# A change to a kernel

A Trainium2 kernel in raw Bass. Each change is traced through the code before it is run; then its result is given, and at the end why.

## The inputs

From the reference program:

~~~python
D_MODEL = 1024
BATCH = 1
SEQ = 512
DEPTH = 2
GRID_W = 64
CTX_LEN = 256
EPS = 1e-6
F_GROUPS = 4
F_GROUP_DIM = D_MODEL // 16
F_WIDTH = F_GROUPS * F_GROUP_DIM
M_HEADS = 4
M_HEAD_DIM = 3 * D_MODEL // 32
M_WIDTH = M_HEADS * M_HEAD_DIM
M_CHUNK = 64
K_CONV = 5
A_HEADS = 4
A_NOPE = 64
A_ROPE = 32
A_V = 3 * D_MODEL // 32
A_WIDTH = A_HEADS * A_V
Q_LORA = D_MODEL // 4
KV_LORA = D_MODEL // 8
Q_BLOCK = 128
ROPE_THETA = 10000.0
MLP_HIDDEN = 4 * D_MODEL
IN_WIDTHS = (F_WIDTH, M_WIDTH, M_WIDTH, M_WIDTH, M_WIDTH, 4 * M_HEADS, Q_LORA, KV_LORA, A_ROPE)
IN_WIDTH = F_WIDTH + 4 * M_WIDTH + 4 * M_HEADS + Q_LORA + KV_LORA + A_ROPE
MIX_WIDTH = F_WIDTH + M_WIDTH + A_WIDTH
HEAD_DIM = 64
A_Q_HEADS = 8
A_KV_HEADS = 2
B_GROUPS = ((128, 1), (512, 4), (2048, 16))
B_HEADS = 4
N_B = len(B_GROUPS)
D_FF = 4 * D_MODEL
A_Q_W = A_Q_HEADS * HEAD_DIM
A_KV_W = A_KV_HEADS * HEAD_DIM
B_W = B_HEADS * HEAD_DIM
IN_W = sum(IN_SIZES)
_drawn_inputs = setup_inputs
def setup_inputs(seed=0):
    out = dict(first_inputs(seed))
    for name, value in second_inputs(seed + 1).items():
        if name != "x":
            out[name + "_2"] = value
    return out
def setup_inputs(seed=0):
    import zlib
    import numpy as np
    out = dict(_drawn_inputs(seed))
    spreads = {}
    factors = {'g_norm1': 8.0,
     'g_norm2': 4.667,
     'g_mlstm': 8.0,
     'g_q_norm': 8.0,
     'g_kv_norm': 8.0,
     'g_final': 3.007,
     'g_mix_2': 4.308,
     'q_norm_a_2': 8.0,
     'k_norm_a_2': 8.0,
     'q_norm_b_2': 8.0,
     'k_norm_b_2': 8.0}
    for name, (base, spread) in spreads.items():
        noise = np.random.default_rng([zlib.crc32(name.encode()), seed]).standard_normal(out[name].shape)
        drawn = base * np.exp(spread * noise) if base else spread * noise
        out[name] = __import__('jax').numpy.asarray(drawn.astype(out[name].dtype))
    for name, factor in factors.items():
        out[name] = (out[name] * factor).astype(out[name].dtype)
    return out
~~~

## The kernel

This version passes the check below. Parts that the changes do not touch are left out, as marked.

~~~python
from contextlib import ExitStack, contextmanager
import concourse.bass as bass
from concourse import mybir
P = 128
D = 1024
KC = D // P
S = 512
C = 256
T_ALL = S + C
NT = S // P
NTC = T_ALL // P
EPS = 1e-6
MH, MD = 4, 96
NOPE, ROPE, AV = 64, 32, 96
# ... lines 15 to 20 left out
PCOLS = 128
NEG = -1e30
PB, PG1, PG2, PGQ, PGKV, PBI, PBF, PCONV, PGM = 0, 48, 56, 64, 66, 67, 68, 69, 109
PQA, PKA, PQB = 64, 65, 66
MODT = 24
MASK_COLS = 2 * 448 + 2 * P
MOD_FIRST, MOD_RING = 6, 3
MOD_EARLY, MOD_NORM, MOD_FOLD = 14, 4, 6
# ... lines 29 to 45 left out
    def next(self, key, k=1):
        self.count[key] = self.count.get(key, 0) + k
        return self._value(key)
# ... lines 49 to 70 left out
def program(nc, io, per_pass):
    with ExitStack() as ctx:
        def sb(name, shape, dt=F32):
            return ctx.enter_context(nc.sbuf_tensor(name, shape, dt))
        def sem(name):
            return ctx.enter_context(nc.semaphore(name))
# ... lines 77 to 87 left out
        prm = sb("prm", [P, PCOLS])
# ... lines 89 to 101 left out
        def area(off, *shape, parts=P):
            n = 1
            for s in shape:
                n *= s
            assert off + n <= ARENA, (off, shape)
            v = arena[0:parts, off:off + n]
            if len(shape) == 2:
                v = v.rearrange("p (a b) -> p a b", b=shape[1])
            if len(shape) == 3:
                v = v.rearrange("p (a b c) -> p a b c", b=shape[1], c=shape[2])
            return v
# ... lines 113 to 117 left out
        job_dve = sem("job_for_dve")
        pair_free = [sem(f"pair_free{i}") for i in range(4)]
# ... lines 120 to 124 left out
        const_in = {n: sem(f"const_in_{n}") for n in ("start", "fourier", "mla", "gqa", "dilated", "mask", "prm")}
# ... lines 126 to 128 left out
        act_pool = sem("act_pool")
# ... lines 130 to 138 left out
        decay_free = sem("decay_free")
        negm_in = sem("negm_rows_spread")
        negm_out = sem("negm_rows_out")
# ... lines 142 to 147 stand in the diff
        mla_scores = sem("mla_scores_for_max")
        mla_shift = sem("mla_shift_ready")
        mla_by_key = sem("mla_scores_by_key")
# ... lines 151 to 251 left out
        a_kr, a_ks = a_p[0], a_p[1]
        q_hi, q_lo, q_32 = ([v[0:96, h, :] for h in range(MH)] for v in (h_hi, h_lo, H32))
        k_hi, k_lo, k_32 = ([v[0:96, MH + h, :] for h in range(MH)] for v in (h_hi, h_lo, H32))
# ... lines 255 to 261 stand in the diff
        B0 = 2 * P + 2 * S
        g_qh, g_ql = u6_hi[:, 0:4, :], u6_lo[:, 0:4, :]
        g_kh, g_kl = u6_hi[:, 4, :], u6_lo[:, 4, :]
        g_nm, g_sel = u6_hi[:, 5, :], u6_lo[:, 5, 0:P]
        g_va = [area(B0 + i * S, NT, P) for i in range(2)]
        GR0 = B0 + 2 * S
        g_sq = [area(GR0 + i * S, S) for i in range(2)]
        g_qg = [area(GR0 + (2 + i) * S, S) for i in range(2)]
# ... lines 270 to 275 stand in the diff
        g_y = [area(GR0 + (7 + i) * S, S) for i in range(2)]
        d_v = area(B0, 3 * NT, 2, 192)
        d_mask = area(B0 + 3 * NT * 384, MASK_COLS)
        R0 = B0 + 3 * NT * 384 + MASK_COLS
        r_sq = [area(R0 + i * S, S) for i in range(2)]
        r_qg = [area(R0 + (2 + i) * S, S) for i in range(2)]
        r_r = [area(R0 + (4 + i) * S, S) for i in range(2)]
        r_qc = [area(R0 + (6 + i) * S, S) for i in range(2)]
# ... lines 284 to 289 stand in the diff
        d_mx = [mxg[:, 8 * i:8 * i + 8].rearrange("p (a b) -> p a b", b=2) for i in range(3)]
        gate = [area(i * KC * S, KC, S) for i in range(2)]
        mx_f = [area(2 * KC * S + i * S, S) for i in range(4)]
# ... lines 293 to 302 left out
        def bank(b):
            return pp[b // 2][:, (b % 2) * S:(b % 2 + 1) * S]
# ... lines 305 to 327 left out
        def dil_mask(n):
            at, k = ((0, 448), (448, 448), (896, P), (896 + P, P))[n]
            m = d_mask[:, at:at + k].unsqueeze(1)
# ... lines 331 to 364 left out
        def decay_parts(j, d, ctx_q):
            cols, diag = spans(j, d, ctx_q)
# ... lines 367 to 379 left out
        def _(sp):
            t = Tally(sp, "sp", per_pass)
            def mod_tile(ti, slot):
                sp.dma_start(mod_first[slot].rearrange("p a b -> p (a b)"), io["modw"][ti]).then_inc(mod_in[slot], 16)
# ... lines 384 to 390 left out
            for slot in range(2):
                sp.wait_ge(w_lo_done, t.next(w_lo_done))
                sp.dma_start(raw[slot][:], io["wt"][slot]).then_inc(raw_in[slot], 16)
# ... lines 394 to 401 left out
            with t.loop(n_tiles // 2 - 1, "tiles") as i:
                for slot in range(2):
                    sp.wait_ge(w_lo_done, t.next(w_lo_done))
                    sp.dma_start(raw[slot][:], io["wt"][i * 2 + (2 + slot)]).then_inc(raw_in[slot], 16)
            for slot in range(2):
                sp.wait_ge(raw_in[slot], 16 * (n_tiles // 2))
# ... lines 408 to 411 left out
        def _(pe):
# ... lines 413 to 423 left out
            def take_pair(p):
                pe.wait_ge(pair_free[p], t.next(pair_free[p]))
            def pair_read(p):
                pe.wait_ge(pair_free[p], t.now(pair_free[p], 1))
            def tile():
                slot = t.tile % 2
                t.tile += 1
                pe.wait_ge(w_lo_done, t.next("w_pe") + 2)
                return w_hi[slot], w_lo[slot]
# ... lines 433 to 455 left out
            def shift_products(w, p, k):
                for c in range(2):
                    cols = slice(k * 256 + c * P, k * 256 + (c + 1) * P)
# ... lines 459 to 508 left out
            def first_mod():
                pe.wait_ge(dve_pe, t.next(dve_pe))
                rows = (pp[0], pp[1], pp[0], pp[2])
                def folded(f):
                    pe.wait_ge(fold_done, f + 1)
                    for c in range(2):
                        for v in range(2):
                            at = S + (MODT - MOD_FOLD + f) * 4 + c * 2 + v
# ... lines 517 to 530 left out
            def mod_row(ti, slot, out):
                pe.wait_ge(mod_in[slot], t.next(mod_in[slot], 16))
# ... lines 533 to 535 left out
            def turn(g, rows, blocks):
                pe.wait_ge(rows_in, t.next(rows_in))
                for c in range(blocks):
                    at = S + 16 * g + 2 * c
# ... lines 540 to 568 left out
            def first_down(w, n):
# ... lines 570 to 581 left out
                for c in range(2):
                    part(c, (3,)).then_inc(job_dve, 1)
# ... lines 584 to 617 left out
            def fourier(n):
# ... lines 619 to 639 left out
                for c in range(2):
                    cols = [slice(c * 256 + a * P, c * 256 + (a + 1) * P) for a in range(2)]
# ... lines 642 to 648 left out
            def mlstm(n):
# ... lines 650 to 658 left out
                for p, src in ((0, gi), (1, ga)):
# ... lines 660 to 662 left out
                    mm.then_inc(job_dve if p == 0 else job_act, 1)
                pair_read(3)
                for i, p in enumerate((2, 3, 0)):
                    take_pair(p)
                    for a in range(2):
                        for c in range(3):
                            at = 384 * a + P * c
# ... lines 670 to 676 left out
                def turn_output(p):
# ... lines 678 to 682 left out
                    mm.then_inc(job_dve, 1)
                project()
                for h in range(MH):
# ... lines 686 to 702 left out
                    for j in range(NTC):
# ... lines 704 to 707 left out
                        for d in range(2):
                            pe.wait_ge(weighted, t.next(weighted))
                            for lo, hi in spans(j, d, ctx_q)[0]:
                                for at in range(lo, hi, P):
                                    i = at // P
                                    col = i * 97 if i < NT else S + (i - NT) * 97
# ... lines 714 to 725 left out
            def mla(n):
# ... lines 727 to 748 left out
                def keys(i, p):
                    at = 2 * MH * P + i * P
                    plain_job(p, [(pp[p][:, a:b], a_hw[:, at:at + P], a_ckv[:, a:b], True, True)
                                  for a, b in segments(T_ALL)], job_act)
                def values(i, p):
                    at = 2 * MH * P + MH * NOPE
# ... lines 755 to 769 left out
                def by_key(s):
                    h, c = s // NTC, s % NTC
                    take_pair(s % 2)
                    cols = segments(S if c < NT else n)
# ... lines 774 to 822 left out
                take_pair(2)
# ... lines 824 to 832 left out
                def part(c, heads):
                    for h in heads:
                        for i, (a, b) in enumerate(passes(w, U)):
# ... lines 836 to 841 left out
                for c in range(3):
                    take_pair(c)
                    part(c, range(3))
                pe.wait_ge(mla_y, t.next(mla_y))
                for c in range(3):
                    part(c, (3,)).then_inc(job_dve, 1)
                take_pair(3)
                part(3, range(MH)).then_inc(tile_used, 1)
                w = tile()
                for c in range(4):
                    feature_job(w, MH, 96, c * P, P, 512, U, n, c, tile_used if c == 3 else job_dve)
            def bank_product(w, c0, width, slot, signal, k_wait=None):
                take_pair(slot)
                for k in range(KC):
                    if k_wait:
                        k_wait(k)
                    for i, (a, b) in enumerate(passes(w, H)):
# ... lines 859 to 870 stand in the diff
                        take_pair(1)
                    for k in ks:
                        for n, (a, b) in enumerate(passes(w, H)):
                            mm = pe.matmul(bank(1), a[:, k * 256 + P:(k + 1) * 256], b[:, k, 0:S],
                                           start=(k == 0 and n == 0), stop=(k == KC - 1 and n == 2))
                    return mm
                def turned():
                    take_pair(1)
                    for c in range(NT):
                        mm = pe.transpose(bank(1)[:, c * P:(c + 1) * P], g_vt[:, c * P:(c + 1) * P], ident[:])
                    mm.then_inc(job_act, 1)
                def maxima(j, part=range(NT)):
# ... lines 883 to 885 left out
                    for i in part:
                        pe.wait_ge(max_done, t.next(max_done))
                        for n in range(len(halves[0][0])):
                            for kv in range(2):
                                q, k = halves[kv][0][n]
                                mm = pe.matmul(bank(4 + 2 * (i % 2) + kv), q[:, i * P:(i + 1) * P], k,
                                               start=(n == 0), stop=(n == len(halves[0][0]) - 1))
                        mm.then_inc(max_scores, 1)
                def scores(s):
# ... lines 895 to 897 left out
                    for n in range(len(halves[0][0])):
                        for kv in range(2):
                            q, k = halves[kv][0][n]
                            pe.matmul(bank(2 * (s % 2) + kv), k[:, c * P:(c + 1) * P], q, start=(n == 0), stop=False)
                    if s == 0:
                        pe.wait_ge(maxt_sb, t.next(maxt_sb))
                    for kv in range(2):
                        nm, sel = halves[kv][1]
                        mm = pe.matmul(bank(2 * (s % 2) + kv), sel, nm, start=False, stop=True)
                    mm.then_inc(st_ready, 1)
                def outputs(s):
# ... lines 909 to 912 left out
                    for kv in range(2):
                        mm = pe.matmul(bank(4 + 2 * (j % 2) + kv), g_va[kv][:, c, :], g_p[s % 3][:, kv, :],
                                       start=(c == 0), stop=(c == NT - 1))
                    mm.then_inc(st_used, 1)
                take_pair(0)
                take_pair(1)
                raw_first_jobs(tile(), (bank(0), bank(1)), S, False, tail_places(S), 2, (job_dve, tile_used), layer == 2)
# ... lines 920 to 941 stand in the diff
                turned()
                maxima(2, late)
# ... lines 944 to 947 left out
                for i in range(NT):
                    mm = pe.transpose(bank(2)[0:8, i * P:(i + 1) * P], g_mx[:, i, :], ident[:])
# ... lines 950 to 958 left out
            def dilated():
                pe.wait_ge(const_in["dilated"], t.next("dilated", 16))
                def take_unit(b):
                    if b == 0:
                        pe.wait_ge(dl_unit_free, t.next(dl_unit_free))
                    else:
                        take_pair(2)
                        take_pair(3)
                def scores(n, b, by_key):
# ... lines 968 to 973 left out
                    for at, width, c, w in dil_blocks(n):
                        for fixed, window in ((hi[0], hi[1]), (lo[0], hi[1]), (hi[0], lo[1])):
                            for hh in range(2):
                                rows = slice(64 * hh, 64 * hh + 64)
                                mm = pe.matmul(dil_unit(b)[:, hh, at:at + width], dil_block(fixed, n, c)[rows],
# ... lines 979 to 997 left out
                def shifted(n, b):
# ... lines 999 to 1001 left out
                    for at, width, shift in parts:
                        for hh in range(2):
                            rows = slice(64 * hh, 64 * hh + 2)
                            mm = pe.matmul(dil_unit(b)[:, hh, at:at + width],
# ... lines 1006 to 1011 left out
                def outputs(pr, n):
# ... lines 1013 to 1015 left out
                    for i, (at, width, c, w) in enumerate(dil_blocks(n)):
                        for hh in range(2):
# ... lines 1018 to 1020 left out
                            mm = pe.matmul(out, v, d_p[(4 * pr + n) % 3][:, hh, at:at + width],
                                           start=(n == i == 0), stop=(n == 3), skip_group_check=True)
                    mm.then_inc(dl_used, 1)
                def values(w, i):
                    take_pair(i)
                    for a in range(2):
                        tok = slice((2 * i + a) * P, (2 * i + a + 1) * P)
                        for k in range(KC):
                            for n, (x_, w_) in enumerate(passes(H, w)):
                                mm = pe.matmul(bank(i)[:, a * 256:(a + 1) * 256], x_[:, k, tok],
# ... lines 1031 to 1033 left out
                def turned(c):
                    take_pair(c)
                    for r in range(NT):
                        mm = pe.transpose(bank(c)[:, r * P:(r + 1) * P], d_vt[c][:, r * P:(r + 1) * P], ident[:])
                    mm.then_inc(job_act, 1)
                for pr in range(2):
# ... lines 1040 to 1042 left out
                        outputs(0, 3)
                    for i in range(6):
                        if pr + i and i + 1 < 6:
# ... lines 1046 to 1052 stand in the diff
                        pe.wait_ge(st_free, t.now(st_free, 2))
                        maxima(0, 0)
                        maxima(1, 1)
# ... lines 1056 to 1098 left out
            def gates():
# ... lines 1100 to 1106 left out
                for _ in range(4):
                    w = tile()
                    for c in range(2):
# ... lines 1110 to 1116 left out
                        mm.then_inc(tile_used if c else job_dve, 1)
# ... lines 1118 to 1141 left out
        def _(act):
# ... lines 1143 to 1150 left out
            def finish(ins, *signals):
                ins.then_inc(own_act, 1)
                act.wait_ge(own_act, t.next(own_act))
                for s in signals:
                    act.sem_inc(s, 1)
            def split():
                slot = t.tile % 2
                t.tile += 1
                act.wait_ge(raw_in[slot], t.next(raw_in[slot], 16))
                act.wait_ge(tile_used, t.next("split"))
                act.activation(w_hi[slot][:], raw[slot][:], ACT.Copy).then_inc(w_hi_done, 1)
            def job(last=False, ahead=0):
                if last:
                    act.wait_ge(tile_used, t.now("split", 1 - ahead))
                else:
                    act.wait_ge(job_act, t.next(job_act))
            def rsqrt_mean(out, psum, width, p, to=act_dve):
                finish(act.activation(out, psum, ACT.Ln, bias=eps[0:out.shape[0], 0:1], scale=1.0 / width),
                       *([pair_free[p]] if p is not None else []))
                act.activation(out, out, ACT.Exp, scale=-0.5).then_inc(to, 1)
            def exp_table():
                act.preload_act_table_set("natural_log_exp_and_others")
            def load_mod(layer, slots, i, s, slot=None):
                slot = s if slot is None else slot
                act.dma_start(slots[slot].rearrange("p a b -> p (a b)"),
                              io["modw"][i * len(slots) + (layer * MODT + s)]).then_inc(mod_in[slot], 16)
            def first_mod():
                act.dma_start(prm[:], io["prm"][0]).then_inc(const_in["prm"], 16)
# ... lines 1179 to 1181 left out
                act.activation(cact[:], cvec, ACT.Exp, scale=-1.0).then_inc(act_dve, 1)
# ... lines 1183 to 1216 left out
            def raw_square(j, n, p, double=False):
# ... lines 1218 to 1222 left out
                act.activation(n_sq[j % 2][:, 0:n], x[:, j, 0:n], ACT.Square).then_inc(act_pool if j < KC - 1 else last_sq, 1)
# ... lines 1224 to 1227 left out
            def raw_norm(n, which, places, r, ring, first=None, early=None, double=False):
# ... lines 1229 to 1233 left out
                if double:
                    act.activation(n_r[:, 0:S], r[:, 0:S], ACT.Exp, scale=-1.0).then_inc(act_dve, 1)
                    act.activation(first_root, halves(r[:, 0:S]), ACT.Exp, scale=-0.5)
                    act.wait_ge(dve_act, t.next(dve_act))
                    act.activation(n_r[:, 0:S], n_r[:, 0:S], ACT.Ln, bias=eps[:, 0:1], scale=1.0 / D).then_inc(act_dve, 1)
                    act.wait_ge(dve_act, t.next(dve_act))
                act.activation(r[:, 0:n], r[:, 0:n], ACT.Exp, scale=-0.5).then_inc(act_dve, 1)
# ... lines 1241 to 1254 left out
            def norm(n, which):
# ... lines 1256 to 1258 left out
                act.activation(n_r[:, 0:n], n_r[:, 0:n], ACT.Exp, scale=-0.5).then_inc(act_dve, 1)
# ... lines 1260 to 1265 left out
            def mlp(n, layer):
# ... lines 1267 to 1269 left out
                def group(i, last, first=False):
# ... lines 1271 to 1273 left out
                    for half in range(2):
# ... lines 1275 to 1284 left out
                        for c in range(2):
# ... lines 1286 to 1289 left out
                            act.activation(u_hi[:, 2 * half + c, 0:n], m_r[c][:, 0:n], ACT.Square).then_inc(hid_hi, 1)
# ... lines 1291 to 1304 left out
                if layer < 3:
                    act.dma_start(prm[:], io["prm"][layer + 1]).then_inc(const_in["prm"], 16)
# ... lines 1307 to 1429 left out
            def mla(n, layer):
# ... lines 1431 to 1449 left out
                ins.then_inc(act_pool, 1)
# ... lines 1451 to 1492 left out
                for h in range(2):
                    ins = act.activation(a_shift[h][:, 0:n], pp[2][0:MH, 0:n], ACT.Copy, scale=-1.0)
                finish(ins, mla_shift)
                for s in range(MH * NTC):
# ... lines 1497 to 1500 left out
                    act.activation(a_p[s % 3][:, 0:k], pp[s % 2][:, 0:k], ACT.Exp, scale=96 ** -0.5)\
# ... lines 1502 to 1511 left out
                for i in range(2):
                    if i:
                        split()
# ... lines 1515 to 1524 stand in the diff
            def gqa_tables():
                act.dma_start(arena[:, 0:B0], io["brope"][0]).then_inc(const_in["gqa"], 16)
                act.activation(g_sel, ident[:], ACT.Copy)
            def first_rope():
                for i in range(2):
                    act.wait_ge(first_out, t.next(first_out))
# ... lines 1531 to 1542 stand in the diff
                def turned():
                    job()
                    src = bank(1).rearrange("p (a b) -> p a b", b=P)
                    act.activation(g_va[0][:, :, 0:64], src[:, :, 0:64], ACT.Copy)
                    act.activation(g_va[1][:, :, 64:128], src[:, :, 64:128], ACT.Copy).then_inc(pair_free[1], 1)
                rope_root(g_r[0])
                split()
                scaled(2, 0, False)
                rope_root(g_r[1])
                scaled(3, 1, True)
                rope_root(g_r[0])
                split()
                scaled(4, 0, False)
                rope_root(g_r[1])
                rope_root(g_r[0])
# ... lines 1558 to 1560 left out
                act.activation(g_nm[0:8, :], bank(2)[0:8, :], ACT.Copy, scale=-1.0)
                act.activation(g_nm[64:72, :], bank(2)[0:8, :], ACT.Copy, scale=-1.0).then_inc(maxt_sb, 1)
                act.dma_start(arena[:, 0:B0], io["brope"][1]).then_inc(const_in["dilated"], 16)
                def sums(j):
                    act.wait_ge(st_used, t.now("st_base") + 4 * (j + 1) + 3)
                    act.activation(g_sum[0:64, :], bank(4 + 2 * (j % 2))[64:128, :], ACT.Copy)
                    act.activation(g_sum[64:128, :], bank(5 + 2 * (j % 2))[0:64, :], ACT.Copy).then_inc(act_dve, 1)
# ... lines 1568 to 1570 left out
                for s in range(4 * NT):
                    act.wait_ge(st_ready, t.next(st_ready))
                    act.wait_ge(st_used, t.next(st_used))
                    act.activation(g_p[s % 3].rearrange("p a b -> p (a b)"), pp[s % 2][:], ACT.Exp, scale=64 ** -0.5)\
# ... lines 1575 to 1582 left out
                t.next("st_base", 4 * NT)
            def dilated():
                def project(i, ahead=False):
# ... lines 1586 to 1592 stand in the diff
                    job(last=i == 1)
                    for a in range(2):
                        src = bank(i)[:, a * 256:(a + 1) * 256].rearrange("p (r h d) -> p r h d", r=2, h=2)
                        ins = act.activation(placed(0, 2 * i + a, slice(0, 2)), src, ACT.Copy)
                    ins.then_inc(pair_free[i], 1)
                def by_feature(c):
                    job(last=c == 1)
                    act.activation(d_vt[c].rearrange("p (r u) -> p r u", r=NT), residue(bank(c)), ACT.Copy)\
                       .then_inc(pair_free[c], 1)
                def turned(g, c):
                    job()
                    out = d_v[:, 4 * g:4 * g + 4, c, :].rearrange("p r (h d) -> p r h d", h=3)[:, :, 0:3:2, :]
                    act.activation(out, bank(c).rearrange("p (r h d) -> p r h d", r=NT, h=2), ACT.Copy)\
# ... lines 1606 to 1610 left out
                def probs(pr, n, b):
# ... lines 1612 to 1614 left out
                    finish(act.activation(d_p[(4 * pr + n) % 3][:, :, 0:k], dil_unit(b)[:, :, 0:k], ACT.Exp,
                                          scale=64 ** -0.5),
                           dl_probs, *((pair_free[2], pair_free[3]) if b else (dl_unit_free,)))
                def sums():
                    act.wait_ge(dl_used, t.next(dl_used, 4) + 3)
                    act.activation(d_sum[0:64], halves(bank(6)[64:128, :]), ACT.Copy)
                    act.activation(d_sum[64:128], halves(bank(7)[0:64, :]), ACT.Copy).then_inc(act_dve, 1)
# ... lines 1622 to 1723 left out
        def _(dve):
# ... lines 1725 to 1739 left out
            def finish(ins, *signals):
                ins.then_inc(own_dve, 1)
                dve.wait_ge(own_dve, t.next(own_dve))
                for s in signals:
                    dve.sem_inc(s, 1)
            def split():
                slot = t.tile % 2
# ... lines 1747 to 1751 left out
            def job(last=False):
                if last:
                    dve.wait_ge(tile_used, t.now("split", 1))
                else:
                    dve.wait_ge(job_dve, t.next(job_dve))
# ... lines 1757 to 1819 left out
            def first_mod():
# ... lines 1821 to 1843 left out
                dve.wait_ge(const_in["prm"], t.next("prm", 16))
                dve.wait_ge(rows_turned, 3)
                set_half(0, PG1)
            def set_half(which, col, final=False):
                at = 24 * which
# ... lines 1849 to 1861 left out
            def next_half_mod(layer):
                dve.wait_ge(const_in["prm"], t.next("prm", 16))
# ... lines 1864 to 1895 left out
            def first_rope():
# ... lines 1897 to 1899 left out
                for c in range(2):
                    job(last=c == 1)
                    dve.tensor_tensor(late_y[c], bank(c), late_r[:, 0:S], ALU.mult).then_inc(first_out, 1)
# ... lines 1903 to 1980 left out
            def mlstm(n):
# ... lines 1982 to 2062 left out
                for h in range(MH):
# ... lines 2064 to 2080 left out
                    for j in range(NTC):
                        job()
                        dve.wait_ge(pv_done, t.next(pv_done))
                        for d in range(2):
                            cols, _ = spans(j, d, ctx_q)
# ... lines 2086 to 2100 left out
            def mla(n):
# ... lines 2102 to 2194 left out
                for i in range(2):
                    if i:
                        split()
                    for c in range(4):
# ... lines 2199 to 2207 stand in the diff
                finish(dve.tensor_tensor(tm, tm, root, ALU.mult))
                finish(dve.tensor_copy(hi, source))
                finish(dve.tensor_tensor(lo, source, back, ALU.subtract), rope_done)
# ... lines 2211 to 2217 stand in the diff
                        src = pp[2 + i % 2][:].rearrange("p (a b) -> p a b", b=S)
                        dve.tensor_reduce(g_mx[:, i, 2 * j:2 * j + 2], src, AX.X, ALU.max).then_inc(max_done, 1)
                rope(0)
# ... lines 2221 to 2233 left out
                for j in range(4):
# ... lines 2235 to 2239 left out
                    dve.tensor_tensor(y[0:64, :], bank(4 + 2 * (j % 2))[0:64, :], g_sum[0:64, :], ALU.mult)
                    finish(dve.tensor_tensor(y[64:128, :], bank(5 + 2 * (j % 2))[64:128, :], g_sum[64:128, :], ALU.mult),
# ... lines 2242 to 2247 left out
            def dilated():
                def rope(i):
                    g, a = i // 2, i % 2
                    hi, back, lo = (dil_part(t6, th, g, a) for t6, th in ((u6_hi, h_hi), (U632, H32), (u6_lo, h_lo)))
                    source = r_tm
# ... lines 2253 to 2259 stand in the diff
                def freed(b):
                    return (pair_free[2], pair_free[3]) if b else (dl_unit_free,)
                def maxima(n, b):
                    finish(masked(n, b))
                    if n < 2:
                        for at, width, c, _ in dil_blocks(n):
                            ins = dve.tensor_reduce(d_mx[0][:, c, :], dil_unit(b)[:, :, at:at + width], AX.X, ALU.max)
# ... lines 2267 to 2282 left out
                def scaled(pr):
                    heard()
                    finish(dve.reciprocal(d_sum, d_sum))
                    dve.tensor_tensor(d_y[pr][0:64], halves(bank(6)[0:64, :]), d_sum[0:64], ALU.mult)
                    finish(dve.tensor_tensor(d_y[pr][64:128], halves(bank(7)[64:128, :]), d_sum[64:128], ALU.mult),
# ... lines 2288 to 2379 left out
        def _(pool):
# ... lines 2381 to 2389 left out
            def add_squares(n, double=False):
                for j in range(KC - 1):
                    pool.wait_ge(act_pool, t.next(act_pool))
# ... lines 2393 to 2434 left out
            def mla():
# ... lines 2436 to 2438 left out
                pool.wait_ge(act_pool, t.next(act_pool))
                for h in range(MH):
                    pool.wait_ge(own_pool, t.next(own_pool))
                    ins = pool.tensor_tensor(k_lo[h][R], a_kr[R, :], k_32[h][R], ALU.subtract)
# ... lines 2443 to 2449 stand in the diff
            pool.memset(eps[:], EPS)
            barrier()
# ... lines 2452 to 2462 left out
            for layer in range(2, 4):
# ... lines 2464 to 2466 left out
                rope_cos(range(5), g_qg, g_qc)
                pool.wait_ge(const_in["dilated"], t.next("dilated", 16))
                rope_cos(range(2), r_qg, r_qc)
                pool.wait_ge(st_free, t.next(st_free, 4) + 2)
                pool.memset(d_v[:, :, :, 64:128], 1.0)
                rope_cos(range(2, 12), r_qg, r_qc)
# ... lines 2473 to 2477 left out
def _w_tile(w, cols=None, rows=P):
    import numpy as np
    k = w.shape[0] // rows
    t = np.zeros((P, TILE), w.dtype)
    t[:rows, :k * w.shape[1]] = w.reshape(k, rows, -1).transpose(1, 0, 2).reshape(rows, -1)
# ... lines 2483 to 2491 left out
def _weights(a):
    import numpy as np
    tiles = []
    fw, mw = 256, MH * MD
    for l in range(2):
# ... lines 2497 to 2502 left out
        g = np.zeros((D, 100), w.dtype)
# ... lines 2504 to 2506 left out
        tiles.append(_w_tile(np.concatenate([g, w[:, v0:v0 + 128]], 1)))
        tiles.append(_w_tile(w[:, v0 + 128:v0 + 384]))
        qk = [_w_tile(np.concatenate([w[:, b + MD * h:b + MD * (h + 1)] for b in (q0, k0)], 1)) for h in range(MH)]
# ... lines 2510 to 2514 left out
        kr = np.zeros((D, 128), w.dtype)
        kr[:, 64:96] = w[:, kr0:kr0 + 32]
        kr[:, 96:128] = w[:, kr0:kr0 + 32][:, _swap32()]
        tiles.append(_w_tile(np.concatenate([w[:, ckv0:ckv0 + 128], kr], 1)))
# ... lines 2519 to 2521 left out
        oa = o[fw + mw:]
        for c in range(2):
# ... lines 2524 to 2530 stand in the diff
            tiles.append(_w_tile(np.concatenate(pair, 1)))
        for pr in range(2):
            for g in range(3):
                b = 768 + 768 * g + 128 * pr
                tiles.append(_w_tile(np.concatenate([w[:, b:b + 128], w[:, b + 256:b + 384]], 1)))
# ... lines 2536 to 2541 left out
        ba = a["w_branch_a_2"][l].reshape(2, 4, 64, D).transpose(1, 0, 2, 3).reshape(512, D)
        br = np.concatenate([ba, a["w_branch_b_2"][l]], 0)
        for i in range(4):
            tiles.append(_w_tile(br[:, 256 * i:256 * (i + 1)]))
        for i in range(4):
# ... lines 2547 to 2552 stand in the diff
def _angles(dim, pos):
    import numpy as np
    inv = (10000.0 ** (-(np.arange(dim // 2, dtype=np.float32) * np.float32(2.0 / dim)))).astype(np.float32)
    return pos.astype(np.float32)[None, :] * inv[:, None]
def _constants():
    import numpy as np
    f4 = np.float32
    def dft(n):
        k = np.arange(n)
        ang = 2 * np.pi * ((k[:, None] * k[None, :]) % n) / n
        return np.cos(ang), np.sin(ang)
    c64, s64 = dft(FG)
    fb = np.zeros((P, 256))
# ... lines 2566 to 2570 left out
    for n in (S, C):
        c, s = dft(n)
        for m in (c, -s):
            m = m / np.sqrt(n * FG)
            parts.append(m.reshape(n // P, P, n).transpose(1, 0, 2).reshape(P, -1))
    fconst = np.concatenate(parts + [fb], 1).astype(f4)
    row, col = np.arange(S) // 64, np.arange(S) % 64
    a8 = [_angles(16, q) for q in (row, col)]
    mrope = np.zeros((P, 2 * S), f4)
    mrope[64:96, 0:S] = np.concatenate([np.cos(a8[0]), np.cos(a8[0]), np.cos(a8[1]), np.cos(a8[1])])
    mrope[96:128, S:] = np.concatenate([-np.sin(a8[0]), np.sin(a8[0]), -np.sin(a8[1]), np.sin(a8[1])])
    a16 = [_angles(32, q) for q in (row, col)]
    a32 = _angles(64, np.arange(S))
    brope = np.zeros((2, P, B_COLS), f4)
# ... lines 2585 to 2601 stand in the diff
    near = np.where(np.abs(u[:, None] - u[None, :]) <= 64, 0.0, NEG)
    comb = np.where((u[:, None] - u[None, :]) % 4 == 0, 0.0, NEG)
    mask = np.concatenate([band[:, 64:], band, band, band[:, :192], near, comb], 1).astype(f4)
    return dict(fconst=fconst, mrope=mrope, brope=brope, mask=mask, ident=np.eye(P, dtype=f4))
B_COLS = 2 * P + 2 * S
def _pack(a):
    import numpy as np
# ... lines 2609 to 2611 left out
    def cols(v):
        return v.reshape(-1, P).T
    x = np.concatenate([a["x"][0], a["ctx"][0]], 0)
    out["xt"] = np.ascontiguousarray(x.T.reshape(KC, P, T_ALL).transpose(1, 0, 2).reshape(P, -1))
    out["gfin"] = np.ascontiguousarray(cols(a["g_final"]))
    prm = np.zeros((4, P, PCOLS), f4)
    cv = np.zeros((4, P, KC, 2), f4)
    modw = np.zeros((4 * MODT, P, KC * 256), f4)
    headw = np.zeros((2, P, HEADW), f4)
    for l in range(4):
# ... lines 2622 to 2626 left out
        prm[l, :, PB:PB + 48] = cols(b[i])
        prm[l, :, PG1:PG1 + 8] = cols(g1[i])
        prm[l, :, PG2 if first else PG2:(PG2) + 8] = cols(g2[i])
        cv[l, :, :, 0], cv[l, :, :, 1] = cols(c0), cols(c1)
        modw[l * MODT:(l + 1) * MODT] = w[i].reshape(KC, P, MODT, 256).transpose(2, 1, 0, 3).reshape(MODT, P, -1)
        if first:
            prm[l, :, PGQ:PGQ + 2] = cols(a["g_q_norm"][i])
            prm[l, :, PGKV] = a["g_kv_norm"][i]
            bg = a["b_gates"][i].reshape(2, 2, MH)
            for d in range(2):
                prm[l, 32 * d:32 * d + MH, PBI] = bg[d, 0]
                prm[l, 32 * d:32 * d + MH, PBF] = bg[d, 1]
            prm[l, 0:MD, PCONV:PCONV + 40] = a["conv_qk"][i].reshape(5, 8, MD).transpose(2, 1, 0).reshape(MD, 40)
            prm[l, 0:MD, PGM:PGM + MH] = a["g_mlstm"][i].reshape(MH, MD).T
            parts, ukv = [], a["w_ukv"][i].reshape(P, MH, NOPE + AV)
            for h in range(MH):
                uq = a["w_uq"][i][:, 96 * h:96 * (h + 1)]
                uq = np.concatenate([uq, uq[:, 64:][:, _swap32()]], 1)
                parts += [uq[0:P], uq[P:]]
# ... lines 2646 to 2653 stand in the diff
    out.update(prm=prm, cv=np.ascontiguousarray(cv.transpose(1, 0, 2, 3).reshape(P, -1)), modw=modw, headw=headw)
    return out
_OUT = (P, KC, S)
# ... lines 2657 to 2661 left out
def kernel(**inputs):
    import numpy as np
    import concourse.bacc as bacc
    from concourse.bass_utils import run_bass_kernel_spmd as run
# ... lines 2666 to 2672 left out
    return np.ascontiguousarray(y.transpose(2, 1, 0).reshape(1, S, D))
~~~

## The check

Each version is built for the chip and then run in the instruction-level simulator with its race detector on. The run must end, and the outputs must be finite and agree with the reference within bounds. A version can fail by a data race, a semaphore race, a deadlock, NaN or inf, wrong values, a read of memory that it has not written, or a refusal by the build. The simulator fills memory that was never written with NaN and refuses most reads of bytes that still belong to an earlier tile.

## Change 1, to the kernel above

~~~diff
--- before.py
+++ after.py
@@ -142,6 +142,8 @@
         weighted = sem("scores_weighted")
         sq_free = sem("square_free")
         rope_done = sem("rope_done")
+        rope_gained = sem("rope_gained")
+        rope_partner = sem("rope_partner_in")
         pv_done = sem("pv_done")
         num_free = sem("num_free")
         mla_ready = sem("mla_head_split")
@@ -255,7 +257,6 @@
         a_shift, a_sel = ([v[96:96 + MH, at + h, :] for h in range(MH)] for v, at in ((h_hi, 0), (h_hi, MH)))
         q_ext, k_ext = ([h_hi[0:96 + MH, at + h, :] for h in range(MH)] for at in (0, MH))
         a_mx = mxg[:, 0:NTC * MH].rearrange("p (a b) -> p a b", b=MH)
-        b_perm = area(0, P)
         b_blk = area(P, P)
         b_cos = area(2 * P, S)
         b_sin = area(2 * P + S, S)
@@ -270,6 +271,7 @@
         g_r = [area(GR0 + (4 + i) * S, S) for i in range(2)]
         g_qc = [area(GR0 + (6 + i) * S, S) for i in range(2)]
         g_tm = area(GR0 + 8 * S, S)
+        g_qs = [area(GR0 + 16 * S + i * S, S) for i in range(2)]
         g_vt = area(GR0 + 9 * S, S)
         g_p = [area(GR0 + 2 * i * S, 2, S) for i in range(3)]
         g_sum = area(GR0 + 6 * S, S)
@@ -284,6 +286,7 @@
         r_tm = area(R0 + 8 * S, S)
         d_p = [area(R0 + (9 + 2 * i) * S, 2, S) for i in range(3)]
         d_nat = area(R0 + 15 * S, S)
+        r_qs = [area(R0 + (13 + i) * S, S) for i in range(2)]
         d_vt = r_sq
         d_y = [x[:, 2 * i:2 * i + 2, S:T_ALL] for i in range(2)]
         d_sum, d_res = x[:, 4:6, S:T_ALL], x[:, 6:8, S:T_ALL]
@@ -859,12 +862,10 @@
                         mm = pe.matmul(bank(slot), a[:, k * width + c0:k * width + c0 + P], b[:, k, 0:S],
                                        start=(k == 0 and i == 0), stop=(k == KC - 1 and i == 2))
                 mm.then_inc(signal, 1)
-            def bank_rope(slot, sq, qg):
+            def bank_rope(slot, sq):
                 pair_read(slot)
                 take_pair(2)
                 pe.matmul(bank(2), b_blk, sq, start=True, stop=True).then_inc(job_act, 1)
-                take_pair(3)
-                pe.matmul(bank(3), b_perm, qg, start=True, stop=True).then_inc(job_dve, 1)
             def gqa(layer):
                 def by_feature(w, ks):
                     if 0 in ks:
@@ -920,22 +921,22 @@
                 for p in range(2, 4):
                     pair_read(p)
                 pe.wait_ge(const_in["gqa"], t.next("gqa", 16))
-                bank_rope(0, g_sq[0], g_qg[0])
+                bank_rope(0, g_sq[0])
                 w = tile()
                 bank_product(w, 0, 256, 0, job_act, h_wait)
-                bank_rope(1, g_sq[1], g_qg[1])
+                bank_rope(1, g_sq[1])
                 bank_product(w, P, 256, 1, tile_used)
-                bank_rope(0, g_sq[0], g_qg[0])
+                bank_rope(0, g_sq[0])
                 t.next(rope_done)
                 early, late = range(2), range(2, NT)
                 maxima(0, early)
                 w = tile()
                 bank_product(w, 0, 256, 0, job_act)
-                bank_rope(1, g_sq[1], g_qg[1])
+                bank_rope(1, g_sq[1])
                 maxima(0, late)
                 by_feature(w, range(4))
                 maxima(1, early)
-                bank_rope(0, g_sq[0], g_qg[0])
+                bank_rope(0, g_sq[0])
                 by_feature(w, range(4, KC)).then_inc(tile_used, 1)
                 maxima(1, late)
                 maxima(2, early)
@@ -1046,7 +1047,7 @@
                             if i % 2:
                                 w = tile()
                             bank_product(w, (i + 1) % 2 * P, 256, (i + 1) % 2, job_act if i % 2 else tile_used)
-                        bank_rope(i % 2, r_sq[i % 2], r_qg[i % 2])
+                        bank_rope(i % 2, r_sq[i % 2])
                     if pr == 0:
                         w = tile()
                         values(w, 0)
@@ -1515,10 +1516,16 @@
                     for c in range(4):
                         raw_square(4 * i + c, n, c)
                         raw_high(4 * i + c, n, 1, False)
-            def rope_scaled(slot, col, qg, sq):
+            def partner(qs, qg):
+                act.wait_ge(rope_gained, t.next(rope_gained))
+                for at in range(0, P, 64):
+                    for a, b in ((at, at + 32), (at + 32, at)):
+                        act.dma_start(qs[a:a + 32, :], qg[b:b + 32, :]).then_inc(rope_partner, 16)
+            def rope_scaled(slot, col, qg, sq, qs):
                 act.wait_ge(rope_done, t.next(rope_done))
-                act.activation(qg, bank(slot), ACT.Copy, scale=prm[:, col:col + 1]).then_inc(act_pool, 1)
+                act.activation(qg, bank(slot), ACT.Copy, scale=prm[:, col:col + 1]).then_inc(rope_gained, 1)
                 act.activation(sq, bank(slot), ACT.Square).then_inc(pair_free[slot], 1)
+                partner(qs, qg)
             def rope_root(out):
                 job()
                 rsqrt_mean(out, bank(2), 64, 2)
@@ -1531,12 +1538,13 @@
                     act.wait_ge(rope_done, t.next(rope_done))
                     col = PKA if i == 0 else PQA
                     act.activation(g_qg[i], late_y[i], ACT.Identity, bias=scaled_bias[:, i:i + 1],
-                                   scale=prm[:, col:col + 1]).then_inc(act_pool, 1)
+                                   scale=prm[:, col:col + 1]).then_inc(rope_gained, 1)
                     act.activation(g_sq[i], late_y[i], ACT.Square, bias=bias[:, i, 0:1]).then_inc(pair_free[i], 1)
+                    partner(g_qs[i], g_qg[i])
             def gqa():
                 def scaled(i, slot, last):
                     job(last=last)
-                    rope_scaled(slot, PQA, g_qg[i % 2], g_sq[i % 2])
+                    rope_scaled(slot, PQA, g_qg[i % 2], g_sq[i % 2], g_qs[i % 2])
                 def by_feature():
                     job(last=True)
                     act.activation(g_vt, bank(1), ACT.Copy).then_inc(pair_free[1], 1)
@@ -1586,7 +1594,7 @@
                     if i % 2 == 0 and not ahead:
                         split()
                     job(last=i % 2 == 1)
-                    rope_scaled(i % 2, PQB + i, r_qg[i % 2], r_sq[i % 2])
+                    rope_scaled(i % 2, PQB + i, r_qg[i % 2], r_sq[i % 2], r_qs[i % 2])
                 def placed(g, c, heads):
                     return d_v[:, 4 * g + c, heads, :].rearrange("p r (h d) -> p r h d", h=3)[:, :, 0:3:2, :]
                 def values(i):
@@ -2199,9 +2207,9 @@
                         job(last=c == 3)
                         raw_residual(j, n, c, 16, 1, n, False)
                         j += 1
-            def bank_rope(tm, qc, root, hi, lo, source, back):
-                job()
-                finish(dve.tensor_tensor(tm, bank(3), b_sin, ALU.mult), pair_free[3])
+            def bank_rope(tm, qs, qc, root, hi, lo, source, back):
+                dve.wait_ge(rope_partner, t.next(rope_partner, 64))
+                finish(dve.tensor_tensor(tm, qs, b_sin, ALU.mult))
                 dve.wait_ge(pool_dve, t.next(pool_dve))
                 finish(dve.tensor_tensor(tm, tm, qc, ALU.add))
                 heard()
@@ -2211,7 +2219,7 @@
             def gqa(layer):
                 def rope(i):
                     hi, lo = (g_kh, g_kl) if i == 0 else (g_qh[:, i - 1, :], g_ql[:, i - 1, :])
-                    bank_rope(g_tm, g_qc[i % 2], g_r[i % 2], hi, lo, g_tm, hi.bitcast(F32))
+                    bank_rope(g_tm, g_qs[i % 2], g_qc[i % 2], g_r[i % 2], hi, lo, g_tm, hi.bitcast(F32))
                 def maxima(j, part=range(NT)):
                     for i in part:
                         dve.wait_ge(max_scores, t.next(max_scores))
@@ -2253,7 +2261,7 @@
                     if g:
                         source = r_tm.rearrange("p (u a b) -> p a b u", a=2, b=2)
                         hi, back, lo = (v.rearrange("p a (b u) -> p a b u", b=2) for v in (hi, back, lo))
-                    bank_rope(r_tm, r_qc[i % 2], r_r[i % 2], hi, lo, source, back)
+                    bank_rope(r_tm, r_qs[i % 2], r_qc[i % 2], r_r[i % 2], hi, lo, source, back)
                 def masked(n, b):
                     dve.wait_ge(dl_scores, t.next(dl_scores))
                     return dve.tensor_tensor(dil_scores(b, n), dil_scores(b, n), dil_mask(n), ALU.add)
@@ -2443,7 +2451,7 @@
                     ins.then_inc(own_pool if h < MH - 1 else pool_dve, 1)
             def rope_cos(part, qg, qc):
                 for i in part:
-                    pool.wait_ge(act_pool, t.next(act_pool))
+                    pool.wait_ge(rope_gained, t.next(rope_gained))
                     pool.wait_ge(rope_done, t.next(rope_done))
                     pool.tensor_tensor(qc[i % 2], qg[i % 2], b_cos, ALU.mult).then_inc(pool_dve, 1)
             pool.memset(ones[:], 1.0)
@@ -2524,7 +2532,7 @@
             tiles.append(_w_tile(oa[:, c * 512:(c + 1) * 512], rows=AV))
         tiles += _mlp_tiles(a["w_up"][l], a["w_down"][l])
     for l in range(2):
-        w = a["w_in_2"][l]
+        w = a["w_in_2"][l][:, _turned_columns()]
         heads = [np.concatenate([w[:, 64 * b:64 * b + 64] for b in (j, j + 4)], 1) for j in range(4)]
         keys, values = w[:, 512:640], w[:, 640:768]
         for pair in ((keys, heads[0]), (heads[1], heads[2]), (heads[3], values)):
@@ -2547,6 +2555,14 @@
             tiles.append(_w_tile(a["w_out_2"][l][:, 256 * i:256 * (i + 1)]))
         tiles += _mlp_tiles(a["w_ff1_2"][l], a["w_ff2_2"][l])
     return np.stack(tiles + [tiles[0]] * 2)
+def _turned_head():
+    import numpy as np
+    return np.arange(64).reshape(2, 2, 16).transpose(1, 0, 2).reshape(-1)
+def _turned_columns():
+    import numpy as np
+    cols = np.arange(768 * 4 + 2048)
+    cols[:640] = (64 * np.arange(10)[:, None] + _turned_head()[None, :]).reshape(-1)
+    return cols
 def _swap32():
     import numpy as np
     return np.arange(32).reshape(2, 2, 8)[:, ::-1].reshape(-1)
@@ -2585,17 +2601,12 @@
     blk = np.zeros((P, P))
     blk[:64, :64] = blk[64:, 64:] = 1.0
     tabs = [
-        (np.concatenate([np.cos(v) for v in (a16[0], a16[0], a16[1], a16[1])]),
-         np.concatenate([-np.sin(a16[0]), np.sin(a16[0]), -np.sin(a16[1]), np.sin(a16[1])]),
-         np.arange(64).reshape(2, 2, 16)[:, ::-1].reshape(-1)),
-        (np.concatenate([np.cos(a32), np.cos(a32)]), np.concatenate([-np.sin(a32), np.sin(a32)]),
-         np.arange(64).reshape(2, 32)[::-1].reshape(-1)),
+        (np.concatenate([np.cos(a16[0]), np.cos(a16[1]), np.cos(a16[0]), np.cos(a16[1])]),
+         np.concatenate([-np.sin(a16[0]), -np.sin(a16[1]), np.sin(a16[0]), np.sin(a16[1])])),
+        (np.concatenate([np.cos(a32), np.cos(a32)]), np.concatenate([-np.sin(a32), np.sin(a32)])),
     ]
-    for b, (cos, sin, partner) in enumerate(tabs):
-        perm = np.zeros((P, P))
-        for half in range(2):
-            perm[64 * half + partner, 64 * half + np.arange(64)] = 1.0
-        brope[b] = np.concatenate([perm, blk, np.tile(cos, (2, 1)), np.tile(sin, (2, 1))], 1)
+    for b, (cos, sin) in enumerate(tabs):
+        brope[b] = np.concatenate([np.zeros((P, P)), blk, np.tile(cos, (2, 1)), np.tile(sin, (2, 1))], 1)
     u = np.arange(P)
     far = np.arange(256)[None, :] - u[:, None]
     band = np.where((far >= 0) & (far <= 128), 0.0, NEG)
@@ -2646,8 +2657,8 @@
             parts += [ukv[:, :, :NOPE].reshape(P, -1), ukv[:, :, NOPE:].reshape(P, -1)]
             headw[l] = np.concatenate(parts, 1)
         else:
-            prm[l, :, PQA] = np.tile(a["q_norm_a_2"][i], 2)
-            prm[l, :, PKA] = np.tile(a["k_norm_a_2"][i], 2)
+            prm[l, :, PQA] = np.tile(a["q_norm_a_2"][i][_turned_head()], 2)
+            prm[l, :, PKA] = np.tile(a["k_norm_a_2"][i][_turned_head()], 2)
             for g in range(3):
                 prm[l, :, PQB + 2 * g] = np.tile(a["q_norm_b_2"][i, g], 2)
                 prm[l, :, PQB + 2 * g + 1] = np.tile(a["k_norm_b_2"][i, g], 2)
~~~

### Trace

1. The diff, hunk by hunk.
 - New semaphores `rope_gained` and `rope_partner`.
 - `b_perm` is dropped. `b_blk`, `b_cos` and `b_sin` keep their offsets.
 - `g_qs[i]` is at `GR0 + 16*S + i*S` and `r_qs[i]` at `R0 + (13+i)*S`.
 - PE `bank_rope` loses `take_pair(3)`, the permuting matmul into bank 3 and its `job_dve` increment. All callers follow.
 - ACT gains `partner`: four SBUF to SBUF DMAs per rope, 32 partitions by 512 fp32 each, every one adding 16 to `rope_partner`. Its callers are `rope_scaled` and `first_rope`.
 - The increment on the scaled copy moves from `act_pool` to `rope_gained`.
 - DVE `bank_rope` waits `rope_partner` by 64 and reads `qs` in place of bank 3. It no longer frees pair 3.
 - Pool `rope_cos` waits `rope_gained`.
 - The host side permutes the q and k columns of branch A, their gains and the tables.

2. Places. B0 = 256 + 1024 = 1280 and GR0 = 2304, so `g_qs` covers 10496 to 11520. R0 = 1280 + 4608 + 1152 = 7040, so `r_qs` covers 13696 to 14720. The existing `d_nat` ends at 7040 + 16*512 = 15232, so both new areas are inside the arena. Every printed g_ area ends below `g_qs` (`g_vt` ends at 2304 + 5120 = 7424).

3. Does `g_qs` collide with the r_ areas? `r_qc[0]` is 10112 to 10624, `r_qc[1]` is 10624 to 11136 and `r_tm` is 11136 to 11648. Pool writes `r_qc` only after a `rope_gained` from the dilated projection. DVE writes `r_tm` after its own gqa ropes. The last read of `g_qs` is in DVE's gqa `rope(4)`, which ends with `finish(..., rope_done)`, and its keys and queries feed the scores before the dilated part. This closes for the printed users.

4. Does `r_qs` collide with `d_p`? `d_p[2]` starts at R0 + 13*S and is two S long, exactly `r_qs[0]` and `r_qs[1]`. `probs(0, 2)` writes it, with index (0 + 2) % 3 = 2, and `outputs(0, 2)` reads it. In pass pr = 1 the first partner DMA writes `r_qs[0]`. It follows `job(...)` on the bank 0 product. Matmuls complete in program order, so it is safe if that product follows `outputs(0, 2)` on PE. The printed order shows `outputs(0, 3)` ahead of the inner loop, but lines 1040 to 1042 are left out. `probs(1, 1)` also uses index 5 % 3 = 2. The interleaving of ropes with maxima there is not printed, so no finding rests on it.

5. Counts. PE drops one `job_dve` per rope and DVE drops one `job()`. Pair 3 loses one take and one release per rope. ACT moves 5 + 12 = 17 increments off `act_pool`, and `rope_cos` moves range(5), range(2) and range(2, 12), also 17, off it. ACT and Pool each wait `rope_gained` once per rope. Four DMAs of 16 match the 64 on DVE. No deadlock appears.

6. Values. `_turned_head()` gives 0..15, 32..47, 16..31, 48..63. The new cosine rows are row, column, row, column, matching that order, and the first half carries the negative sine. An original partner at distance 16 is now at distance 32. `partner` copies b to a for (0,32), (32,0), (64,96) and (96,64), the same exchange. Both q and k are permuted, so their dot products keep their value. Columns 0..639 cover eight query heads and two key heads, and values start at 640. Branch B already had its partner at distance 32. Gains are permuted alike. Values close if timing is right.

7. Legality and reuse. Source and destination are SBUF, fp32 and contiguous in the free dimension, and the partitions are in dim 0. `partner` waits `rope_gained` before its DMAs read `qg`, so the ACT write has completed. `qg[i % 2]` is rewritten after the `rope_done` wait, and DVE signals that after its wait for the partner rows. Provided that DVE wait is exact, reuse is ordered. That proviso needs its own step.

8. Can the DVE wait be met by other increments? Trace `first_rope`. On DVE, both `late_y[c]` products signal `first_out` before `rope(0)`. On ACT, trip i = 0 writes `g_qg[0]`, waits `rope_gained` and issues four DMAs, for increments 0 to 64. Nothing on ACT waits for `rope_partner`. Trip i = 1 waits `first_out` and `rope_done`, writes `g_qg[1]` and issues four more DMAs on the same semaphore, for increments up to 128. Does the `rope_done` wait hold trip 1 until `rope(0)` is finished? The buffers are two deep, and PE also issues `bank_rope(1, ...)` after `bank_rope(0, ...)` without waiting for DVE's rope 0. ACT reaches `rope_root(g_r[0])` only in `gqa()`, after `first_rope` has issued both items, and `rope(0)` needs that root. So item 1 cannot be waiting for rope 0, or nothing would run. Eight DMAs are then in flight on one semaphore.

9. DVE's first wait is for base + 64. The Trainium skill's DMA page says completion is not FIFO per issuing engine. It also says two in-flight DMAs sharing a semaphore let a later one's early engine increments fill the earlier one's count. With 32 partitions, k = 16, so each DMA's sixteen +1 writes are independent. Forty-eight from item 0 plus sixteen from item 1 give 64 while one quarter of `g_qs[0]` is still old. Being issued on one ACT queue does not close this. The same overlap recurs in steady state: slot i + 1 is gated by rope i - 1, not rope i. The kernel's other ring loads, `raw_in[slot]` and `mod_in[slot]`, have one semaphore per slot; `rope_partner` has one for both.

10. What ordering went with the removed job? PE waits `const_in["gqa"]` before its first `bank_rope`, and its `job_dve` used to bring that order to DVE's read of `b_sin`. Now DVE waits only for `rope_partner`, then reads `b_sin`. The `pool_dve` wait comes after that multiply. Item 0 comes from `raw_first_jobs`, issued before PE's wait for the tables. The table DMA and the partner DMAs share the ACT queue and each runs on k = 16 engines, where an increment lands only after that engine's earlier writes, so the full counts of the partner DMAs would cover an earlier table DMA. An earlier DVE wait could stand in the omitted lines 1897 to 1899. As printed, rope 0's read of `b_sin` is then only as well ordered as the `rope_partner` wait of step 9, a possible data race. For the dilated part, PE waits `const_in["dilated"]` at the start of `dilated()`, before the products there, which covers `b_sin`.

11. Weighing. Values, counts and space close. The first fault met is the wait on `rope_partner` in gqa `rope(0)`, which increments from two items in flight can satisfy. It is met one instruction before the `b_sin` read. The data race ranks second, since it depends partly on omitted lines. Passing would require the detector to treat DMAs of one queue as completing in order. The forecast is a semaphore race.

Verdict before the run: it fails with a semaphore race (chance of passing: 24 in 100).

### Result

The version failed with a semaphore race.

~~~text
SemaphoreRace: DVE (I-19885) waits for semaphore $148 rope_partner_in >= 64, which can be met by Activation (I-14953) (incremented it to 16), Activation (I-14954) (incremented it to 32), Activation (I-14955) (incremented it to 48), Activation (I-14956) (incremented it to 64) and also by Activation (I-14962) (incremented it to 80), Activation (I-14963) (incremented it to 96), Activation (I-14964) (incremented it to 112), Activation (I-14965) (incremented it to 128): on hardware the wait may pass after either.
~~~

## Trying a fix

Step 9 found it: `rope_partner_in` carries both slots. The message's increments to 16 through 64 are one item's four DMAs, and those to 80 through 128 are the next item's four. DVE's wait for 64 can count either set. The `pool_dve` wait is also moved ahead of step 10's `b_sin` read.

~~~diff
--- before.py
+++ after.py
@@ -144,5 +144,5 @@
         rope_done = sem("rope_done")
         rope_gained = sem("rope_gained")
-        rope_partner = sem("rope_partner_in")
+        rope_partner = [sem(f"rope_partner_in{i}") for i in range(2)]
         pv_done = sem("pv_done")
         num_free = sem("num_free")
@@ -1517,14 +1517,14 @@
                         raw_square(4 * i + c, n, c)
                         raw_high(4 * i + c, n, 1, False)
-            def partner(qs, qg):
+            def partner(slot, qs, qg):
                 act.wait_ge(rope_gained, t.next(rope_gained))
                 for at in range(0, P, 64):
                     for a, b in ((at, at + 32), (at + 32, at)):
-                        act.dma_start(qs[a:a + 32, :], qg[b:b + 32, :]).then_inc(rope_partner, 16)
+                        act.dma_start(qs[a:a + 32, :], qg[b:b + 32, :]).then_inc(rope_partner[slot], 16)
             def rope_scaled(slot, col, qg, sq, qs):
                 act.wait_ge(rope_done, t.next(rope_done))
                 act.activation(qg, bank(slot), ACT.Copy, scale=prm[:, col:col + 1]).then_inc(rope_gained, 1)
                 act.activation(sq, bank(slot), ACT.Square).then_inc(pair_free[slot], 1)
-                partner(qs, qg)
+                partner(slot, qs, qg)
             def rope_root(out):
                 job()
@@ -1541,5 +1541,5 @@
                                    scale=prm[:, col:col + 1]).then_inc(rope_gained, 1)
                     act.activation(g_sq[i], late_y[i], ACT.Square, bias=bias[:, i, 0:1]).then_inc(pair_free[i], 1)
-                    partner(g_qs[i], g_qg[i])
+                    partner(i, g_qs[i], g_qg[i])
             def gqa():
                 def scaled(i, slot, last):
@@ -2208,8 +2208,8 @@
                         raw_residual(j, n, c, 16, 1, n, False)
                         j += 1
-            def bank_rope(tm, qs, qc, root, hi, lo, source, back):
-                dve.wait_ge(rope_partner, t.next(rope_partner, 64))
+            def bank_rope(slot, tm, qs, qc, root, hi, lo, source, back):
+                dve.wait_ge(rope_partner[slot], t.next(rope_partner[slot], 64))
+                dve.wait_ge(pool_dve, t.next(pool_dve))
                 finish(dve.tensor_tensor(tm, qs, b_sin, ALU.mult))
-                dve.wait_ge(pool_dve, t.next(pool_dve))
                 finish(dve.tensor_tensor(tm, tm, qc, ALU.add))
                 heard()
@@ -2220,5 +2220,5 @@
                 def rope(i):
                     hi, lo = (g_kh, g_kl) if i == 0 else (g_qh[:, i - 1, :], g_ql[:, i - 1, :])
-                    bank_rope(g_tm, g_qs[i % 2], g_qc[i % 2], g_r[i % 2], hi, lo, g_tm, hi.bitcast(F32))
+                    bank_rope(i % 2, g_tm, g_qs[i % 2], g_qc[i % 2], g_r[i % 2], hi, lo, g_tm, hi.bitcast(F32))
                 def maxima(j, part=range(NT)):
                     for i in part:
@@ -2262,5 +2262,5 @@
                         source = r_tm.rearrange("p (u a b) -> p a b u", a=2, b=2)
                         hi, back, lo = (v.rearrange("p a (b u) -> p a b u", b=2) for v in (hi, back, lo))
-                    bank_rope(r_tm, r_qs[i % 2], r_qc[i % 2], r_r[i % 2], hi, lo, source, back)
+                    bank_rope(i % 2, r_tm, r_qs[i % 2], r_qc[i % 2], r_r[i % 2], hi, lo, source, back)
                 def masked(n, b):
                     dve.wait_ge(dl_scores, t.next(dl_scores))
~~~

Each slot's semaphore gets 64 per item, and the `rope_done` wait likely holds a slot's next DMAs until DVE has passed its wait. Waiting `pool_dve` first brings the order that Pool needs for `b_cos`, in the same table DMA, to `b_sin`. One semaphore is added and no count changes. The remaining risk is a hidden data race: `r_qs` shares bytes with `d_p[2]`, and earlier users of the `g_qs` bytes may stand in left-out lines. Chance of passing: 66 in 100.

The patched version passed the check.

The pass confirms that one semaphore per slot removes the reported race. Moving the `pool_dve` wait ahead of the `b_sin` multiply adds order. It gives up the overlap of that multiply with Pool's `qc` product. The forecast's `rope_done` gating and Pool's wait for the first table rest partly on left-out lines, and `r_qs` over `d_p[2]` stays open for a reader. The patched version was not run on a chip.

## Why change 1 failed

The deciding rule is in the Trainium skill's DMA page: on a shared semaphore a later DMA's early engine increments can fill an earlier one's count, and one issuing engine gives no FIFO completion. A chip could be harmed: the multiply by `b_sin` could read old partner rows. This was not tried on a chip. Before the change PE formed the partner rows in bank 3, and `job_dve` told DVE.

The trace in hindsight. The forecast was right, and steps 8 and 9 decide the case. Step 10 goes too far where it says that PE's wait for `const_in["dilated"]` covers `b_sin` in the dilated part. PE's loop there skips the product at pr = 0, i = 0 (`if pr + i and i + 1 < 6`), and ACT's `project` takes `ahead`, so the first dilated products may be issued in left-out lines before that wait. DVE's first dilated read of `b_sin` in each layer then rests, like the one in gqa, on the `rope_partner` wait. Step 8 leaned partly on the argument that the kernel would otherwise not run, since the initial `rope_done` credits are not printed. Step 4 left the pr = 1 interleaving open for left-out lines. Step 10's doubt about `b_sin` is not in the message, and the patched version does not settle whether it was a fault, since it moves the `pool_dve` wait ahead of the multiply. That wait brings the table's order in the dilated part, where Pool's wait for `const_in["dilated"]` is printed; in gqa it rests on left-out Pool lines.

To carry over. When a PE product is replaced by DMAs into a ring of slots, check whether the next slot's DMAs can start before the consumer's wait for the current one has passed. If they can, and nothing orders them after the completion of the current slot's DMAs either, one shared semaphore is not enough for a wait that counts only the current slot's DMAs: give each slot its own, or add one of those two orders.
